# A change to a kernel

A Trainium2 kernel in raw Bass for eight cores. Each change is traced through the code before it is run; then its result is given, and at the end why.

## The inputs

From the reference program:

~~~python
D_MODEL = 1024
BATCH = 4
SEQ = 4096
DEPTH = 1
DEC_BATCH = 32
DEC_SEQ = 32
PAST_LEN = 2048
CHUNK = 64
Q_BLOCK = 128
PLE_DIM = 256
EPS = 1e-6
A_HEADS = D_MODEL // 128
A_DIM = 64
A_VDIM = 2 * A_DIM
R_HEADS = D_MODEL // 128
R_DK = 64
R_DV = 128
ROPE_BASE = 10000.0
D_FF = -(-8 * D_MODEL // (3 * 256)) * 256
IN_WIDTHS = (
    A_HEADS * 2 * A_DIM,
    A_HEADS * 2 * A_DIM,
    A_HEADS * A_VDIM,
    R_HEADS * R_DK,
    R_HEADS * R_DK,
    R_HEADS * R_DV,
    R_HEADS * R_DV,
    D_MODEL,
    D_MODEL,
)
IN_WIDTH = sum(IN_WIDTHS)
def setup_inputs(seed: int = 0) -> dict:
    key = jax.random.key(seed)
    ks = jax.random.split(key, 24)
    f32 = jnp.float32
    def nrm(k, shape, s):
        return jax.random.normal(k, shape, f32) * s
    def gain(k, shape):
        return 1.0 + 0.02 * jax.random.normal(k, shape, f32)
    return {
        "x_prompt": nrm(ks[0], (BATCH, SEQ, D_MODEL), 1.0),
        "x_sample": nrm(ks[1], (DEC_BATCH, DEC_SEQ, D_MODEL), 1.0),
        "cache_attn_k": nrm(ks[2], (DEPTH, DEC_BATCH, PAST_LEN, A_HEADS, 2 * A_DIM), 1.0),
        "cache_attn_v": nrm(ks[3], (DEPTH, DEC_BATCH, PAST_LEN, A_HEADS, A_VDIM), 1.0),
        "state_ret": nrm(ks[4], (DEPTH, DEC_BATCH, R_HEADS, R_DK, R_DV), 0.5),
        "p_prompt": nrm(ks[5], (DEPTH, BATCH, SEQ, PLE_DIM), 1.0),
        "p_sample": nrm(ks[6], (DEPTH, DEC_BATCH, DEC_SEQ, PLE_DIM), 1.0),
        "w_in": nrm(ks[7], (DEPTH, D_MODEL, IN_WIDTH), D_MODEL ** -0.5),
        "g_mix_norm": gain(ks[8], (DEPTH, D_MODEL)),
        "g_q_norm": gain(ks[9], (DEPTH, A_DIM)),
        "g_k_norm": gain(ks[10], (DEPTH, A_DIM)),
        "lam_q": nrm(ks[11], (DEPTH, 2, A_DIM), 0.1),
        "lam_k": nrm(ks[12], (DEPTH, 2, A_DIM), 0.1),
        "g_sub_norm": gain(ks[13], (DEPTH, A_VDIM)),
        "g_ret_norm": gain(ks[14], (DEPTH, R_HEADS, R_DV)),
        "w_o": nrm(ks[15], (DEPTH, D_MODEL, D_MODEL), D_MODEL ** -0.5),
        "g_ffn_norm": gain(ks[16], (DEPTH, D_MODEL)),
        "w_ff_gate": nrm(ks[17], (DEPTH, D_MODEL, D_FF), D_MODEL ** -0.5),
        "w_ff_up": nrm(ks[18], (DEPTH, D_MODEL, D_FF), D_MODEL ** -0.5),
        "w_ff_down": nrm(ks[19], (DEPTH, D_FF, D_MODEL), D_FF ** -0.5),
        "g_ple_norm": gain(ks[20], (DEPTH, D_MODEL)),
        "w_ple": nrm(ks[21], (DEPTH, PLE_DIM, D_MODEL), PLE_DIM ** -0.5),
        "w_ple_gate": nrm(ks[22], (DEPTH, D_MODEL, D_MODEL), D_MODEL ** -0.5),
    }
~~~

## The kernel

This version passes the check below. Parts that the changes do not touch are left out, as marked.

~~~python
import math
import numpy as np
from contextlib import ExitStack
import concourse.bass as bass
import concourse.mybir as mybir
from concourse.bass_utils import run_bass_kernel_spmd
F32 = mybir.dt.float32
BF16 = mybir.dt.bfloat16
AF = mybir.ActivationFunctionType
ALU = mybir.AluOpType
AX = mybir.AxisListType
D = 1024
NH = 8
# ... lines 14 to 18 left out
EPS = 1e-6
NOWN = 17
NOTH = 16
NLB = NOWN + NOTH
SAMP = 16
# ... lines 24 to 31 left out
def bc_rows(dram_ap_1d_tensor, offset, n, nparts=128):
    return bass.AP(dram_ap_1d_tensor, offset, [[0, nparts], [1, n]])
# ... lines 34 to 59 left out
def attention_tiles():
    tiles, n = [], 0
    halves = [(136 * h + HALF_FIRST + (HALF_STEP if h < NH - 1 else HALF_STEP_LAST) * c, h, c) for h in range(NH) for c in range(8)]
    def put_halves(upto):
        while halves and halves[0][0] <= upto:
            _, h, c = halves.pop(0)
# ... lines 66 to 70 left out
            tiles.extend(("P", h, i, g) for g in range(i + 1))
# ... lines 72 to 75 left out
def last_of_block(tile):
    kind, _, i, g = tile
# ... lines 78 to 82 left out
        if tiles[k][0] == "P":
# ... lines 84 to 89 left out
            items.append((("S",) + tiles[k], cost(k, "S")))
        if k >= AHEAD:
            items.append((("V",) + tiles[k - AHEAD], cost(k - AHEAD, "V")))
# ... lines 93 to 143 left out
HT_SLOTS = 2
# ... lines 145 to 150 left out
        kind = item[0]
        if kind in "OXY" and item[3] < 3 or kind == "V" and not last_of_block(item[1:]):
# ... lines 153 to 165 left out
    for at, item in order:
# ... lines 167 to 189 left out
GA_RING, R_RING, Q_RING = 12, 11, 11
# ... lines 191 to 199 left out
    at = {item: n for n, item in enumerate(TENSOR)}
# ... lines 201 to 217 left out
class Need:
    def __init__(self, e):
        self.e, self.met = e, {}
    def wait_ge(self, sem, count):
        if count > self.met.get(sem.name, 0):
            self.met[sem.name] = count
            self.e.wait_ge(sem, count)
def build_program():
    nc = bass.Bass("TRN2", target_bir_lowering=False)
    def din(name, shape, dt=F32):
        return nc.dram_tensor(name, list(shape), dt, kind="ExternalInput").ap()
    def dout(name, shape, dt=F32):
        return nc.dram_tensor(name, list(shape), dt, kind="ExternalOutput").ap()
    env = dict(nc=nc)
    for name, shape in [
            ("x_own", [NOWN * 128, D]), ("x_oth", [NOTH * 128, D]), ("p_own", [NOWN * 128, PLE]), ("ckT", [4, NH, 128, PAST]),
            ("cvp", [4, NH, 128, 16 * 128]), ("sr", [NH, 64, 4 * 128]), ("w_in", [NH, 128, 8 * 1024]), ("w_o", [D, D]),
            ("w_g", [D, DFF]), ("w_u", [D, DFF]), ("w_d", [DFF, D]), ("w_ple", [PLE, D]), ("w_pg", [D, D]), ("g_mix", [1, D]),
# ... lines 236 to 242 stand in the diff
        env[name] = dout(name, shape)
    env["hT_scr"] = nc.dram_tensor("hT_scr", [NLB, 128, 8 * 128], BF16).ap()
    with ExitStack() as top:
        def sb(stack, name, shape, dt=F32):
            return stack.enter_context(nc.sbuf_tensor(name, list(shape), dt))
        def sem(name):
            return top.enter_context(nc.semaphore(name))
        env.update(sem=sem, sb=sb, psum=top.enter_context(nc.psum_tensor("psum", [128, 4096], F32)),
                   ident=sb(top, "ident", [128, 128], BF16), epsT=sb(top, "epsT", [128, 1]),
                   mixT=sb(top, "mixT", [128, NH, NOWN * 128], BF16), W=sb(top, "W", [128, 2, 8, 1024], BF16), wo_in=sem("wo_in"))
# ... lines 253 to 260 left out
def norm_phase(st, nc, sem, sb, psum, ident, epsT, x_own, x_oth, g_mix, c_ident, hT_scr, **_):
    NX, NB = 6, 3
# ... lines 263 to 277 left out
    def pT(n):
        b = 4 + n % 4
        return psum[:, b * 512:(b + 1) * 512].bitcast(BF16)
    with nc.Block() as block:
# ... lines 282 to 331 left out
        def tensor_engine(e):
            q = Need(e)
            q.wait_ge(id_cast, 1)
            for n in range(N):
# ... lines 336 to 338 left out
                for kt in range(8):
                    mm = e.transpose(out=pT(n)[:, kt * 128:(kt + 1) * 128], in_=hb[:, n % NB, kt * 128:(kt + 1) * 128],
                                     identity=ident[:, :])
                mm.then_inc(hT_filled, 1)
        def gpsimd_engine(e):
            q = Need(e)
            for n, lb in enumerate(A_ORDER):
                q.wait_ge(hs_odd if n % 2 else hs_even, n // 2 + 1)
                e.dma_start(out=hT_scr[lb], in_=hs[:, n % NB, :]).then_inc(hs_out[n % NB], 16)
# ... lines 348 to 351 left out
        block.vector(vector_engine)
# ... lines 353 to 369 stand in the diff
    lex = sb(st, "lex", [128, 2])
# ... lines 371 to 373 left out
    KT = sb(st, "KT", [128, 2, NLB, 128], BF16)
    V = sb(st, "V", [128, 2, NLB, 130], BF16)
    QT = sb(st, "QTz", [128, Q_RING + 1, 2, 128], BF16)
# ... lines 377 to 383 stand in the diff
    ss = sb(st, "ss", [128, 6])
    lns = sb(st, "lns", [128, 6])
    rs = sb(st, "rs", [128, 6])
    knb = sb(st, "knb", [128, 2, 3, 128], BF16)
# ... lines 388 to 401 stand in the diff
    sg = sb(st, "sg", [128, 4, 128])
    GA = sb(st, "GA", [128, GA_RING + 1, 128])
    R = sb(st, "R", [128, R_RING + 1, 128])
# ... lines 405 to 411 stand in the diff
    el, ssu, lnu, rsu = [sb(st, n, [128, MERGE_RING]) for n in ("el", "ssu", "lnu", "rsu")]
# ... lines 413 to 416 left out
    def sems(*names):
        return [sem("B_" + n) for n in names]
    def slots(name, n):
# ... lines 420 to 426 stand in the diff
    proj_filled, proj_drained, x_filled, x_drained, S_done, AT_done = sems("proj_filled", "proj_drained", "x_filled", "x_drained", "S", "AT")
    s_filled, exp_done, pv_done, oa_drained = sems("s_filled", "exp", "pv", "oa_drained")
    lns_done, Lg_done, Ls_done, Sg_done, lnr_done, lnu_done = sems("lns", "Lg", "Ls", "Sg", "lnr", "lnu")
    sq_done, ss_done, rs_done, kn_done, knb_done, rt1_done, rt2_done, rot_done, kf_done, vr_done = sems(
        "sq", "ss", "rs", "kn", "knb", "rt1", "rt2", "rot", "kf", "vr")
    R_done = sem("B_R")
    sa_done, ga_done, sg_done, Sf_done, Sbf_done, ssr_done, rsr_done = sems(
        "sa", "ga", "sg", "Sf", "Sbf", "ssr", "rsr")
    l2r_done, lr_done, el_done, u_done, ssu_done, rsu_done, An_done, mixb_done = sems(
        "l2r", "lr", "el", "u", "ssu", "rsu", "An", "mixb")
# ... lines 437 to 443 stand in the diff
        return SHARED[(kind,) + divmod(u, NOWN)]
# ... lines 445 to 451 left out
    with nc.Block() as block:
        def sync_engine(e):
            q = Need(e)
            def fetch_hT(u):
# ... lines 456 to 459 left out
                e.dma_start(out=hT[:, u % HT_SLOTS, 0:n, :, :], in_=hT_scr[2 * t:2 * t + n].rearrange("b p (k c) -> p b k c", k=8)).then_inc(
                    ht_in[u % HT_SLOTS], 16)
# ... lines 462 to 473 stand in the diff
                if 1 <= u < NSTEP - HT_SLOTS + 1:
                    fetch_hT(u + HT_SLOTS - 1)
                if t == 3 and h:
                    q.wait_ge(x_drained, SHARED["MS", h - 1])
                    e.dma_start(out=ret_s[h - 1], in_=s0h[:, :, :].rearrange("d s e -> d (s e)")).then_inc(ret_s_out, 16)
                    q.wait_ge(Sf_done, 2 * h)
                    e.dma_start(out=ret_p[h - 1], in_=Sf[:, 1, :]).then_inc(ret_p_out, 16)
                if t == 3:
                    q.wait_ge(ret_s_out, 16 * h)
                    e.dma_start(out=s0h[:, :, :], in_=sr[h].rearrange("d (s e) -> d s e", s=4)).then_inc(s0_in, 16)
                q.wait_ge(kf_done, u + 1)
                e.dma_start(out=k_own[tok, h * 128:(h + 1) * 128], in_=kf[:, u % 2, :]).then_inc(k_out[u % 2], 16)
                q.wait_ge(proj_drained, fill_no("Y", h, t) + 1)
                e.dma_start(out=v_own[tok, h * 128:(h + 1) * 128], in_=zy[:, u % 2, 0:128]).then_inc(v_out[u % 2], 16)
            q.wait_ge(x_drained, SHARED["MS", NH - 1])
            e.dma_start(out=ret_s[NH - 1], in_=s0h[:, :, :].rearrange("d s e -> d (s e)")).then_inc(ret_s_out, 16)
# ... lines 490 to 496 left out
        def tensor_engine(e):
            q = Need(e)
            def project(kind, h, t, p):
# ... lines 500 to 505 left out
                for kt in (2 * p, 2 * p + 1):
                    mm = e.matmul(bank(b, 0, w), lhsT=hT[:, u % HT_SLOTS, 1 if kind == "O" else 0, kt, :], rhs=W[:, h % 2, kt, c0:c0 + w],
                                  start=(kt == 0), stop=(kt == 7))
                if p == 3:
                    mm.then_inc(proj_filled, 1)
            def hold_shared(item):
                q.wait_ge(x_drained, SHARED[item] - 1)
            def turn(h, t):
                u = 17 * h + t
                hold_shared(("T", h, t))
                q.wait_ge(knb_done, u + 1)
                for j in range(3 if t < SAMP else 2):
# ... lines 518 to 524 stand in the diff
                hold_shared(("R", h, t))
                if u < NSTEP:
# ... lines 527 to 536 stand in the diff
                    q.wait_ge(AT_done, v)
                    q.wait_ge(Sbf_done, v + 1)
                    if v % NOWN < SAMP:
# ... lines 540 to 556 stand in the diff
                b = SCORE_BANKS[n % len(SCORE_BANKS)]
                u = 17 * h + (i if kind == "P" else SAMP)
                q.wait_ge(exp_done, n - len(SCORE_BANKS) + 1)
                q.wait_ge(x_drained, shared("T", u))
# ... lines 561 to 568 stand in the diff
                else:
                    s = 32 * (i // 2)
                    queries = QT[:, slot(u, Q_RING), :, s:s + 32]
                    if g == 0:
                        q.wait_ge(kc_in[i % 2], 16 * (4 * h + i // 2 + 1))
                        for k in range(8):
# ... lines 575 to 582 stand in the diff
                end = ("E", h, i) if kind == "P" else ("E", h, SAMP, i)
                ob = sums_bank(end)
# ... lines 585 to 588 left out
                q.wait_ge(exp_done, n + 1)
                if kind == "P":
                    for k in range(2):
                        for m in range(2):
                            mm = e.matmul(bank(ob, m * 129, (m + 1) * 129), lhsT=PT[:, n % 4, k * 256 + m * 128:k * 256 + (m + 1) * 128],
# ... lines 594 to 613 stand in the diff
                hold_shared(("TM", blocks))
                for k, block_ in enumerate(blocks):
# ... lines 616 to 621 stand in the diff
                    project(*item)
                elif kind == "T":
# ... lines 624 to 628 left out
                elif kind == "S":
                    scores(*item[1:])
                elif kind == "V":
# ... lines 632 to 634 left out
        def scalar_engine(e):
# ... lines 636 to 638 left out
            def evict(kind, h, t):
# ... lines 640 to 647 left out
                if kind == "O":
                    e.activation(out=z[:, u % 2, ZO:ZO + 448], in_=bank(b, 0, 448), func=AF.Copy).then_inc(proj_drained, 1)
                elif kind == "X":
                    e.activation(out=z[:, u % 2, 0:512], in_=bank(b), func=AF.Copy)
                    e.activation(out=Eg[:, u % 2, 0:128], in_=bank(b, 0, 128), func=AF.Exp, scale=-1.0).then_inc(proj_drained, 1)
                else:
                    q.wait_ge(v_out[u % 2], 16 * (u // 2))
                    e.activation(out=zy[:, u % 2, :], in_=bank(b, 0, 256), func=AF.Copy)
                    e.activation(out=Eg[:, u % 2, 128:384], in_=bank(b, 256, 512), func=AF.Exp, scale=-1.0).then_inc(proj_drained, 1)
            def weights(kind, h, i, g):
                n = TILE[kind, h, i, g]
                w = tile_size(kind, g)
# ... lines 660 to 668 stand in the diff
                q.wait_ge(rs_done, u)
                q.wait_ge(kn_done, u)
                e.activation(out=lns[:, 0:n], in_=ss[:, 0:n], func=AF.Ln, scale=1.0 / 64, bias=epsT[:, :]).then_inc(lns_done, 1)
                q.wait_ge(lns_done, u + 1)
                e.activation(out=rs[:, 0:n], in_=lns[:, 0:n], func=AF.Exp, scale=-0.5).then_inc(rs_done, 1)
            def gate_logs(h, t):
# ... lines 675 to 677 left out
                e.activation(out=Eg[:, u % 2, :], in_=Eg[:, u % 2, :], func=AF.Ln, bias=one[:, :]).then_inc(Lg_done, 1)
            def gate_values(h, t):
                u = 17 * h + t
                q.wait_ge(Ls_done, u + 1)
                e.activation(out=Eg[:, u % 2, 128:384], in_=Eg[:, u % 2, 128:384], func=AF.Exp, scale=-1.0).then_inc(Sg_done, 1)
# ... lines 683 to 699 left out
            for item in ORDER:
# ... lines 701 to 712 left out
                    block_scale(*item[1:])
                elif kind == "S":
# ... lines 715 to 721 stand in the diff
            e.memset(one[:, :], 1.0)
            e.tensor_scalar(out=gsubs[:, :], in0=gsubs[:, :], scalar1=1.0 - LAM_INIT, scalar2=None, op0=ALU.mult).then_inc(gains_done, 1)
# ... lines 724 to 726 left out
            e.tensor_scalar(out=neglam[:, :], in0=ldif[:, :], scalar1=-LAM_INIT, scalar2=None, op0=ALU.add).then_inc(lam_done, 1)
            q.wait_ge(pads_set, 1)
            e.tensor_copy(out=V[:, 0, 1, 128:129], in_=ov[:, :])
            e.tensor_copy(out=V[:, 1, 1, 128:129], in_=ov[:, :]).then_inc(ov_set, 1)
            q.wait_ge(gains_done, 1)
            q.wait_ge(lam_done, 1)
            def heads_of(u, n, c0, w):
                return bass.AP(z, (u % 2) * 960 + c0, [[1920, 128], [192, n], [1, w]])
            def norms(h, t):
# ... lines 736 to 739 left out
                e.tensor_tensor(out=kn[:, 0:n, :], in0=src, in1=src, op=ALU.mult).then_inc(sq_done, 1)
                q.wait_ge(sq_done, u + 1)
                q.wait_ge(lns_done, u)
                e.tensor_reduce(out=ss[:, 0:2 * n], in_=kn[:, 0:n, :].rearrange("p j (c d) -> p (j c) d", c=2), axis=AX.X, op=ALU.add).then_inc(ss_done, 1)
            def normalise(h, t):
# ... lines 745 to 747 left out
                e.tensor_tensor(out=kn[:, 0:n, :].rearrange("p j (c d) -> p j c d", c=2),
                                in0=bass.AP(z, (u % 2) * 960 + ZQ, [[1920, 128], [192, n], [64, 2], [1, 64]]),
                                in1=bass.AP(rs, 0, [[6, 128], [2, n], [1, 2], [0, 64]]), op=ALU.mult).then_inc(kn_done, 1)
# ... lines 751 to 758 stand in the diff
                                in0=bass.AP(z, (u % 2) * 960 + ZQ + 128, [[1920, 128], [192, n], [32, 2], [1, 32]]),
# ... lines 760 to 770 stand in the diff
                q.wait_ge(sg_done, u - 1)
                e.tensor_tensor(out=sa[:, u % 2, :], in0=Eg[:, u % 2, 256:384], in1=z[:, u % 2, ZG:ZG + 128], op=ALU.mult).then_inc(sa_done, 1)
            def evict_turn(h, t):
                u = 17 * h + t
                q.wait_ge(x_filled, SHARED["T", h, t])
                if t < SAMP:
                    e.tensor_copy(out=KT[:, h % 2, 2 * t:2 * t + 2, :], in_=pT[:, 128:384].rearrange("p (b c) -> p b c", b=2))
                else:
# ... lines 779 to 804 stand in the diff
                q.wait_ge(x_filled, shared("R", v + 1))
                q.wait_ge(R_done, v - 1)
                e.tensor_copy(out=orb[:, v % 2, :], in_=pOR).then_inc(x_drained, 1)
            def retention_norm(v):
                q.wait_ge(x_drained, shared("R", v + 1))
                q.wait_ge(lnr_done, v - 1)
                q.wait_ge(ssr_done, v)
                e.scalar_tensor_tensor(out=junk[:, 0, :], in0=orb[:, v % 2, :], scalar=1.0, in1=orb[:, v % 2, :], op0=ALU.mult, op1=ALU.mult,
                                       accum_out=ssr[:, v % 2:v % 2 + 1]).then_inc(ssr_done, 1)
            def advance_streams(h):
# ... lines 815 to 821 stand in the diff
                q.wait_ge(pv_done, TILE[tile] + 1)
                b = sums_bank(item)
                if i == SAMP:
                    o = oas[:, :]
                    rows = slice(32 * (m // 2), 32 * (m // 2) + 32)
                    if m % 2 == 0:
                        e.tensor_copy(out=oas[rows, :], in_=psum[rows, b * 512:b * 512 + 258]).then_inc(oa_drained, 1)
                    else:
                        q.wait_ge(oa_drained, BLOCK_END["E", h, i, m - 1])
                        e.tensor_tensor(out=oas[rows, :], in0=psum[rows, b * 512:b * 512 + 258], in1=oas[rows, :], op=ALU.add).then_inc(
# ... lines 832 to 872 left out
            def evict_mix(blocks):
                q.wait_ge(x_filled, SHARED["TM", blocks])
                for k, (h, i) in enumerate(blocks):
                    mm = e.tensor_copy(out=mixT[:, h, i * 128:(i + 1) * 128], in_=pT[:, k * 128:(k + 1) * 128])
# ... lines 877 to 904 left out
        def gpsimd_engine(e):
# ... lines 906 to 911 left out
            def load_cache(n):
# ... lines 913 to 917 left out
                e.dma_start(out=Vc[:, half, :, 0:128],
                            in_=cvp[m, h, :, half * 1024:half * 1024 + 1024].rearrange("p (b d) -> p b d", b=8)).then_inc(vc_in[half], 16)
            def swing(h, t):
                u, n = 17 * h + t, 3 if t < SAMP else 2
                q.wait_ge(proj_drained, fill_no("X", h, t) + 1)
                q.wait_ge(rot_done, u - 1)
                e.tensor_tensor(out=rt2[:, u % 2, 0:n, :].rearrange("p j (a b) -> p j a b", a=2),
                                in0=bass.AP(z, (u % 2) * 960 + ZQ + 160, [[1920, 128], [192, n], [-32, 2], [1, 32]]),
                                in1=bass.AP(sinT, t * 192, [[NOWN * 192, 128], [64, n], [32, 2], [1, 32]]), op=ALU.mult).then_inc(rt2_done, 1)
            def key_out(h, t):
# ... lines 928 to 934 stand in the diff
                q.wait_ge(proj_drained, fill_no("Y", h, t) + 1)
                if h >= 2 and t in (0, SAMP):
                    q.wait_ge(pv_done, last_tile["P" if t == 0 else "C", h - 2] + 1)
                if u >= 4:
                    q.wait_ge(x_filled, shared("R", u - 3))
                own = 2 if t == SAMP else 0
                if t < SAMP:
                    e.tensor_copy(out=V[:, h % 2, 2 * t + 1, 0:128], in_=z[:, u % 2, ZOV:ZOV + 128])
                    e.tensor_scalar(out=vrp[:, u % 4, 1, :], in0=z[:, u % 2, ZOV + 128:ZOV + 256], scalar1=dec[:, 1, h:h + 1], scalar2=0.0,
                                    op0=ALU.mult, op1=ALU.add)
                else:
                    if h:
                        q.wait_ge(x_filled, SHARED["MS", h - 1])
                    for s in range(4):
                        e.tensor_scalar(out=vrs[:, s, :], in0=zy[:, u % 2, 128:256], scalar1=dec[:, 3 + s, h:h + 1], scalar2=0.0,
# ... lines 950 to 957 left out
            def branch_gate(h, t):
# ... lines 959 to 962 left out
                e.tensor_tensor(out=GA[:, slot(u, GA_RING), :], in0=Eg[:, u % 2, 128:256], in1=gsubs[:, :], op=ALU.mult).then_inc(ga_done, 1)
            def swish(h, t):
                u = 17 * h + t
                q.wait_ge(sa_done, u + 1)
                e.tensor_tensor(out=sg[:, u % 4, :], in0=sa[:, u % 2, :], in1=grns[:, h * 128:(h + 1) * 128], op=ALU.mult).then_inc(sg_done, 1)
            def gate_retention(v):
                q.wait_ge(x_drained, shared("R", v + 1))
# ... lines 970 to 972 left out
                e.tensor_tensor(out=R[:, slot(v, R_RING), :], in0=orb[:, v % 2, :], in1=sg[:, v % 4, :], op=ALU.mult).then_inc(R_done, 1)
            def state_copy(h, t):
                u = 17 * h + t
                if t == SAMP:
# ... lines 977 to 995 stand in the diff
                    swing(*item[1:])
# ... lines 997 to 1060 left out
    for _ in range(11):
# ... lines 1062 to 1077 left out
    for at, item in TENSOR_C:
        kind, b = item[0], item[-1]
# ... lines 1080 to 1111 left out
def output_phase(st, nc, sem, sb, psum, ident, epsT, mixT, W, wo_in, x_own, p_own, w_g, w_u, w_d, w_ple, w_pg, g_ffn, g_ple,
# ... lines 1113 to 1159 left out
    with nc.Block() as block:
# ... lines 1161 to 1216 left out
        def tensor_engine(e):
            q = Need(e)
            def out_project(b):
# ... lines 1220 to 1222 left out
                for n in range(2):
                    for hh in range(8):
                        mm = e.matmul(banks("P", k, n * 512, (n + 1) * 512), lhsT=mixT[:, hh, b * 128:(b + 1) * 128],
                                      rhs=Wo[:, hh, n * 512:(n + 1) * 512], start=(hh == 0), stop=(hh == 7))
                mm.then_inc(filled["P"][k % 2], 1)
            def turn(s, b):
# ... lines 1229 to 1231 left out
                for kt in range(8):
                    mm = e.transpose(out=banks("U", k).bitcast(BF16)[:, kt * 128:(kt + 1) * 128],
                                     in_=hb[:, (NOWN * s + b) % 2, kt * 128:(kt + 1) * 128], identity=ident[:, :])
                mm.then_inc(filled["U"][k % 2], 1)
            def gate_up(f, c):
# ... lines 1237 to 1239 left out
                for w, w_in_, ring in ((Wg, wg_in, "G"), (Wu, wu_in, "U")):
# ... lines 1241 to 1243 left out
                    for kt in range(8):
                        mm = e.matmul(banks(ring, k, 0, c1 - c0), lhsT=w[:, slab % 2, kt, (f % 2) * 128:(f % 2 + 1) * 128],
                                      rhs=hT2[:, kt, c0:c1], start=(kt == 0), stop=(kt == 7))
                    mm.then_inc(filled[ring][k % 2], 1)
            def down(g, b):
# ... lines 1249 to 1255 left out
                for n in range(2):
                    for fl in range(w):
                        mm = e.matmul(banks("P", k, n * 512, (n + 1) * 512), lhsT=actT[:, g % 2, fl, b * 128:(b + 1) * 128],
                                      rhs=Wd[:, g % 2, fl, n * 512:(n + 1) * 512], start=(fl == 0), stop=(fl == w - 1))
                mm.then_inc(filled["P"][k % 2], 1)
            def turn_ple(b):
# ... lines 1262 to 1264 left out
                for k2 in range(2):
                    mm = e.transpose(out=banks("U", k).bitcast(BF16)[:, k2 * 128:(k2 + 1) * 128],
                                     in_=pb[:, b % 2, k2 * 128:(k2 + 1) * 128], identity=ident[:, :])
                mm.then_inc(filled["U"][k % 2], 1)
            def ple_gate(b):
# ... lines 1270 to 1273 left out
                for n in range(2):
                    for kt in range(8):
                        mm = e.matmul(banks("P", k, n * 512, (n + 1) * 512), lhsT=hT2[:, kt, b * 128:(b + 1) * 128],
# ... lines 1277 to 1280 left out
                for n, ring in enumerate(("G", "G2")):
                    k = FILL_C[ring, "PG", b]
                    hold(q, "G", k)
                    for k2 in range(2):
                        mm = e.matmul(banks("G", k), lhsT=plT[:, b % 2, k2, :], rhs=Wple[:, k2, n * 512:(n + 1) * 512],
# ... lines 1286 to 1357 left out
                e.tensor_tensor(out=x1[:, b, :], in0=banks("P", k), in1=xt[:, b % 2, :], op=ALU.add).then_inc(drained["P"][k % 2], 1)
# ... lines 1359 to 1377 left out
                e.tensor_tensor(out=x1[:, b, :], in0=banks("P", k), in1=x1[:, b, :], op=ALU.add).then_inc(drained["P"][k % 2], 1)
# ... lines 1379 to 1384 left out
                    e.tensor_tensor(out=xt[:, b % 2, half], in0=banks("G", k), in1=xt[:, b % 2, half], op=ALU.mult).then_inc(
                        drained["G"][k % 2], 1)
# ... lines 1387 to 1404 left out
def _consts(p):
# ... lines 1406 to 1421 left out
    c["c_sin"] = np.ascontiguousarray(np.stack([-sin, sin], axis=-2).transpose(2, 0, 1, 3, 4))
    log_g = np.log1p(-np.exp2(-5.0 - np.arange(NH, dtype=np.float64)))
    kscale = 64 ** -0.5
    j = r.astype(np.float64)[:, None]
    dec = [np.exp(log_g * (255.0 - j)) * kscale, np.exp(log_g * (127.0 - j)) * kscale, np.exp(log_g * (31.0 - j % 32)) * kscale]
    dec += [np.where(r[:, None] // 32 == s, dec[2], 0.0) for s in range(4)]
    c["c_dec"] = np.stack(dec, axis=1).astype(f32)
    cat = np.stack([np.exp(-256.0 * log_g), np.exp(-32.0 * log_g)])
    c["c_cat"] = np.ascontiguousarray(np.broadcast_to(cat, (128, 2, NH))).astype(f32)
    epsr = [EPS * np.exp(-2.0 * log_g * (j + 1.0)), EPS * np.exp(-2.0 * log_g * (j % 32 + 1.0))]
    c["c_epsr"] = np.stack(epsr, axis=1).astype(f32)
    tri = (r[:, None] <= r[None, :])
    same = (r[:, None] // 32 == r[None, :] // 32)
    c["c_tri"] = np.stack([tri, tri & same], axis=1).astype(f32)
# ... lines 1436 to 1442 stand in the diff
    for h in range(NH):
        cols = [w[:, 5120 + h * 128: 5120 + (h + 1) * 128],
# ... lines 1445 to 1452 left out
        segs.append(np.concatenate(cols, axis=1).reshape(8, 128, 1024).transpose(1, 0, 2).reshape(128, 8 * 1024))
    return np.ascontiguousarray(np.stack(segs, axis=0))
def make_in_maps(inputs):
    f = lambda a: np.ascontiguousarray(np.asarray(a, dtype=np.float32))
    xp = f(inputs["x_prompt"]).reshape(4, 32, 128, D)
# ... lines 1458 to 1475 left out
    for c in range(8):
        b, p = c // 2, c % 2
        own = list(range(p, 32, 2))
# ... lines 1479 to 1490 left out
def assemble(results):
# ... lines 1492 to 1499 left out
    for c in range(8):
        b, p = c // 2, c % 2
        own = list(range(p, 32, 2))
# ... lines 1503 to 1522 left out
~~~

## The check

Each version is built for the chip and then run in the instruction-level simulator with its race detector on. The run must end, and the outputs must be finite and agree with the reference within bounds. A version can fail by a data race, a semaphore race, a deadlock, NaN or inf, wrong values, a read of memory that it has not written, or a refusal by the build. The simulator fills memory that was never written with NaN and refuses most reads of bytes that still belong to an earlier tile. The race detector takes semaphore waits and drains, with what follows from them, as order. Queue order serves between TensorE's matmuls and transposes, except in the row-tile case below; on another engine it does not order a compute instruction's write after an earlier compute instruction's read, whatever the distance. It also counts as data races, when nothing orders them, two engines on one PSUM bank and 32-partition quadrant, reads included; two matmuls from different row tiles of one tiling mode into one bank and quadrant; and two Pool instructions in which different Q7 cores both read or both write the same 16 partitions, the cores being counted from each operand's start partition. A wait on an engine's compute instruction covers its earlier compute instructions. Most reads of SBUF or PSUM bytes last written under another tensor's name are refused, padding included.

## Change 1, to the kernel above

~~~diff
--- before.py
+++ after.py
@@ -236,7 +236,7 @@
             ("g_ffn", [1, D]), ("g_ple", [1, D]), ("g_q", [1, 64]), ("g_k", [1, 64]), ("g_sub", [1, 128]), ("g_rn", [1, NH * 128]),
             ("lam_q", [1, 128]), ("lam_k", [1, 128]), ("c_ident", [128, 128]), ("c_cos", [128, NOWN, 3, 32]),
             ("c_sin", [128, NOWN, 3, 2, 32]), ("c_dec", [128, 7, NH]), ("c_cat", [128, 2, NH]), ("c_epsr", [128, 2, NH]),
-            ("c_tri", [128, 2, 128]), ("c_chn", [64, 4, NH]), ("c_ov", [128, 1]), ("c_mrow", [1, 256])]:
+            ("c_tri", [128, 2, 128]), ("c_chn", [64, 4, NH]), ("c_ov", [128, 1]), ("c_mrow", [128, 256]), ("c_smask", [128, 4])]:
         env[name] = din(name, shape)
     for name, shape in [("y_own", [NOWN * 128, D]), ("k_own", [NOWN * 128, D]), ("v_own", [NOWN * 128, D]),
                         ("ret_p", [NH, 64, 128]), ("ret_s", [NH, 64, 4 * 128])]:
@@ -353,17 +353,18 @@
         block.tensor(tensor_engine)
         block.gpsimd(gpsimd_engine)
 def attention_phase(st, nc, sem, sb, psum, ident, epsT, mixT, W, wo_in, w_o, ckT, cvp, sr, w_in, g_q, g_k, g_sub, g_rn, lam_q, lam_k, c_cos,
-                    c_sin, c_dec, c_cat, c_epsr, c_tri, c_chn, c_ov, c_mrow, k_own, v_own, ret_p, ret_s, hT_scr, **_):
+                    c_sin, c_dec, c_cat, c_epsr, c_tri, c_chn, c_ov, c_mrow, c_smask, k_own, v_own, ret_p, ret_s, hT_scr, **_):
     cosT = sb(st, "cosT", [128, NOWN, 3, 32])
     sinT = sb(st, "sinT", [128, NOWN, 3, 2, 32])
     dec = sb(st, "dec", [128, 7, NH])
     cat = sb(st, "cat", [128, 2, NH])
     epsr = sb(st, "epsr", [128, 2, NH])
-    tri = sb(st, "tri", [128, 2, 128])
+    tri = sb(st, "tri", [128, 2, 128], BF16)
     chn = sb(st, "chn", [64, 4, NH])
     ov = sb(st, "ov", [128, 1])
-    mrow = sb(st, "mrow", [1, 256], BF16)
-    G = sb(st, "G", [128, 6, 64])
+    mrow = sb(st, "mrow", [128, 256], BF16)
+    smask = sb(st, "smask", [128, 4])
+    G = sb(st, "G", [128, 3, 64])
     gsubs = sb(st, "gsubs", [128, 128])
     grns = sb(st, "grns", [128, NH * 128])
     lred = sb(st, "lred", [128, 2])
@@ -377,7 +378,7 @@
     KcT = sb(st, "KcT", [128, 2, PAST // 2], BF16)
     Vc = sb(st, "Vc", [128, 2, 8, 130], BF16)
     s0h = sb(st, "s0h", [64, 4, 128])
-    s0b = sb(st, "s0b", [64, 4, 128], BF16)
+    s0b = sb(st, "s0b", [128, 4, 128], BF16)
     z = sb(st, "z", [128, 2, 960])
     zy = sb(st, "zy", [128, 2, 256])
     kn = sb(st, "kn", [128, 3, 128])
@@ -388,14 +389,14 @@
     kf = sb(st, "kf", [128, 2, 128])
     rt1 = sb(st, "rt1", [128, 3, 64])
     rt2 = sb(st, "rt2", [128, 2, 3, 64])
-    rot = sb(st, "rot", [128, 4, 3, 64], BF16)
+    rot = sb(st, "rot", [128, 4, 256], BF16)
     vrp = sb(st, "vrp", [128, 4, 2, 128], BF16)
     vrs = sb(st, "vrs", [128, 4, 128], BF16)
-    trT = sb(st, "trT", [64, 3, 2, 128], BF16)
+    trT = sb(st, "trT", [128, 3, 2, 128], BF16)
     AT = sb(st, "AT", [128, 2, 128], BF16)
     S = sb(st, "S", [64, 128])
     Sf = sb(st, "Sf", [64, 2, 128])
-    Sbf = sb(st, "Sbf", [64, 2, 128], BF16)
+    Sbf = sb(st, "Sbf", [128, 2, 128], BF16)
     Eg = sb(st, "Eg", [128, 2, 384])
     one = sb(st, "one", [128, 1])
     sa = sb(st, "sa", [128, 2, 128])
@@ -405,7 +406,7 @@
     orb = sb(st, "orb", [128, 2, 128])
     ssr, lnr = [sb(st, n, [128, 2]) for n in ("ssr", "lnr")]
     rsr = sb(st, "rsr", [128, R_RING + 1])
-    PT = sb(st, "PT", [128, 4, 512], BF16)
+    PT = sb(st, "PT", [128, 4, 608], BF16)
     oa = sb(st, "oa", [128, 258])
     oas = sb(st, "oas", [128, 258])
     l2r, lr = [sb(st, n, [128, 1]) for n in ("l2r", "lr")]
@@ -420,7 +421,7 @@
         return [sem("B_%s%d" % (name, k)) for k in range(n)]
     consts_in, lprod_done, lred_done, lex_done, ldif_done, lam_done, gains_done, pads_set, ov_set = sems(
         "consts_in", "lprod", "lred", "lex", "ldif", "lam", "gains", "pads_set", "ov_set")
-    mrow_in = sem("B_mrow_in")
+    mrow_in, tri_in, rot_set = sem("B_mrow_in"), sem("B_tri_in"), sem("B_rot_set")
     w_got, kc_in, vc_in, k_out, v_out = [slots(n, 2) for n in ("w_in", "kc_in", "vc_in", "k_out", "v_out")]
     ht_in = slots("ht_in", HT_SLOTS)
     s0_in, ret_s_out, ret_p_out = sems("s0_in", "ret_s_out", "ret_p_out")
@@ -437,7 +438,9 @@
     def bank(b, c0=0, c1=512):
         return psum[:, b * 512 + c0:b * 512 + c1]
     pT = bank(4).bitcast(BF16)
-    pM, pAT, pOR, pMF, pMS = bank(4, 0, 128)[0:64, :], bank(4, 128, 256), bank(4, 256, 384), bank(4, 384, 512)[0:64, :], bank(4)[0:64, :]
+    pM, pAT, pOR, pMF, pMS = bank(4, 0, 128), bank(4, 128, 256), bank(4, 256, 384), bank(4, 384, 512), bank(4)
+    def rotated(u, j):
+        return rot[:, u % 4, 64 * j:64 * j + 128]
     merged = [item[1:] for item in ORDER if item[0] == "EN"]
     MERGE = {b: n for n, b in enumerate(merged)}
     def shared(kind, u):
@@ -462,12 +465,12 @@
             for u in range(HT_SLOTS):
                 fetch_hT(u)
             for dst, src in [(cosT[:, :, :, :], c_cos), (sinT[:, :, :, :, :], c_sin), (dec[:, :, :], c_dec), (cat[:, :, :], c_cat),
-                             (epsr[:, :, :], c_epsr), (tri[:, :, :], c_tri), (chn[:, :, :], c_chn), (ov[:, :], c_ov),
+                             (epsr[:, :, :], c_epsr), (chn[:, :, :], c_chn), (ov[:, :], c_ov), (smask[:, :], c_smask),
                              (gsubs[:, :], bc_rows(g_sub.tensor, 0, 128)), (grns[:, :], bc_rows(g_rn.tensor, 0, NH * 128)),
                              (kf[:, 0, :], bc_rows(lam_q.tensor, 0, 128)), (kf[:, 1, :], bc_rows(lam_k.tensor, 0, 128))]:
                 e.dma_start(out=dst, in_=src).then_inc(consts_in, 16)
-            for j in range(6):
-                e.dma_start(out=G[:, j, :], in_=bc_rows((g_q if j < 2 else g_k).tensor, 0, 64)).then_inc(consts_in, 16)
+            for j in range(3):
+                e.dma_start(out=G[:, j, :], in_=bc_rows((g_k if j else g_q).tensor, 0, 64)).then_inc(consts_in, 16)
             for u in range(NSTEP):
                 h, t = divmod(u, NOWN)
                 tok = slice(t * 128, (t + 1) * 128)
@@ -518,7 +521,7 @@
                     e.transpose(out=pT[:, j * 128:(j + 1) * 128], in_=knb[:, u % 2, j, :], identity=ident[:, :])
                 q.wait_ge(rot_done, u + 1)
                 for j in range(2):
-                    mm = e.transpose(out=pT[0:64, (3 + j) * 128:(4 + j) * 128], in_=rot[:, u % 4, j, :], identity=ident[:, :])
+                    mm = e.transpose(out=pT[:, (3 + j) * 128:(4 + j) * 128], in_=rotated(u, j), identity=ident[:, :])
                 mm.then_inc(x_filled, 1)
             def retention(h, t):
                 u = 17 * h + t
@@ -527,10 +530,10 @@
                     q.wait_ge(vr_done, u + 1)
                     if t < SAMP:
                         if t:
-                            e.matmul(pM, lhsT=rot[:, (u - 1) % 4, 1, :], rhs=vrp[:, (u - 1) % 4, 0, :], start=True, stop=False)
-                        e.matmul(pM, lhsT=rot[:, u % 4, 2, :], rhs=vrp[:, u % 4, 1, :], start=(t == 0), stop=True)
+                            e.matmul(pM, lhsT=rotated(u - 1, 1), rhs=vrp[:, (u - 1) % 4, 0, :], start=True, stop=False)
+                        e.matmul(pM, lhsT=rotated(u, 2), rhs=vrp[:, u % 4, 1, :], start=(t == 0), stop=True)
                     else:
-                        e.matmul(pMF, lhsT=rot[:, (u - 1) % 4, 1, :], rhs=vrp[:, (u - 1) % 4, 0, :], start=True, stop=True)
+                        e.matmul(pMF, lhsT=rotated(u - 1, 1), rhs=vrp[:, (u - 1) % 4, 0, :], start=True, stop=True)
                     mm = e.matmul(pAT, lhsT=trT[:, u % 3, 1, :], rhs=trT[:, u % 3, 0, :], start=True, stop=True)
                 if u:
                     v = u - 1
@@ -540,17 +543,16 @@
                         e.matmul(pOR, lhsT=AT[:, v % 2, :], rhs=vrp[:, v % 4, 0, :], start=True, stop=False)
                         mm = e.matmul(pOR, lhsT=trT[:, v % 3, 0, :], rhs=Sbf[:, v % 2, :], start=False, stop=True)
                     else:
+                        e.matmul(pOR, lhsT=AT[:, v % 2, :], rhs=vrp[:, v % 4, 0, :], start=True, stop=False, skip_group_check=True)
                         for s in range(4):
                             own = slice(32 * s, 32 * s + 32)
-                            e.matmul(pOR[own, :], lhsT=AT[:, v % 2, own], rhs=vrp[:, v % 4, 0, :], start=True, stop=False,
-                                     tile_position=(0, 32 * s))
-                            mm = e.matmul(pOR[own, :], lhsT=trT[:, v % 3, 0, own], rhs=s0b[:, s, :], start=False, stop=True,
-                                          tile_position=(0, 32 * s))
+                            mm = e.matmul(pOR[own, :], lhsT=trT[:, v % 3, 0, own], rhs=s0b[:, s, :], start=False, stop=(s == 3),
+                                          skip_group_check=True, tile_position=(0, 32 * s))
                 mm.then_inc(x_filled, 1)
             def stream_states(h):
                 u = 17 * h + SAMP
                 hold_shared(("MS", h))
-                e.matmul(pMS, lhsT=rot[:, u % 4, 1, :], rhs=vrs[:, :, :].rearrange("p s c -> p (s c)"), start=True, stop=True).then_inc(
+                e.matmul(pMS, lhsT=rotated(u, 1), rhs=vrs[:, :, :].rearrange("p s c -> p (s c)"), start=True, stop=True).then_inc(
                     x_filled, 1)
             def scores(kind, h, i, g):
                 n = TILE[kind, h, i, g]
@@ -561,8 +563,8 @@
                 if kind == "P":
                     queries = QT[:, slot(u, Q_RING), :, :].rearrange("p m q -> p (m q)")
                     if g == i:
-                        e.matmul(bank(b, 0, 256).rearrange("p (m q) -> p m q", m=2)[:, :, 0:64], lhsT=mrow[0:1, 0:128],
-                                 rhs=mrow[0:1, 128:256].rearrange("p (m q) -> p m q", m=2), start=True, stop=False, skip_group_check=True)
+                        e.matmul(bank(b, 0, 256).rearrange("p (m q) -> p m q", m=2)[:, :, 0:64], lhsT=mrow[:, 0:128],
+                                 rhs=mrow[:, 128:256].rearrange("p (m q) -> p m q", m=2), start=True, stop=False, skip_group_check=True)
                     for k in range(2):
                         mm = e.matmul(bank(b, k * 256, (k + 1) * 256), lhsT=KT[:, h % 2, 2 * g + k, :], rhs=queries,
                                       start=(k == 1 or g < i), stop=True, skip_group_check=True)
@@ -575,8 +577,7 @@
                             mm = e.matmul(bank(b, k * 64, (k + 1) * 64), lhsT=KcT[:, i % 2, k * 128:(k + 1) * 128], rhs=queries,
                                           start=True, stop=True)
                     else:
-                        mm = e.matmul(psum[s:s + 32, b * 512:b * 512 + 64], lhsT=KT[:, h % 2, 32, s:s + 32], rhs=queries, start=True,
-                                      stop=True, tile_position=(0, s))
+                        mm = e.matmul(bank(b, 0, 64), lhsT=KT[:, h % 2, 32, :], rhs=queries, start=True, stop=True)
                 mm.then_inc(s_filled, 1)
             def weigh(kind, h, i, g):
                 n = TILE[kind, h, i, g]
@@ -594,20 +595,13 @@
                                           rhs=V[:, h % 2, 2 * g + k, 0:129], start=(g == 0 and k == 0 and m == 0),
                                           stop=(g == i and k == 1 and m == 1), skip_group_check=True)
                 else:
-                    s = 32 * (i // 2)
-                    rows = slice(s, s + 32)
                     q.wait_ge(vc_in[i % 2], 16 * (4 * h + i // 2 + 1))
                     for k in range(8 if g == 0 else 1):
                         for m in range(2):
-                            c = k * 64 + m * 32
-                            out = psum[rows, ob * 512 + m * 129:ob * 512 + (m + 1) * 129]
-                            if g == 0:
-                                mm = e.matmul(out, lhsT=PT[:, n % 4, c:c + 32], rhs=Vc[:, i % 2, k, 0:129],
-                                              start=(k == 0 and m == 0), stop=(i % 2 == 0 and k == 7 and m == 1), skip_group_check=True,
-                                              tile_position=(0, s))
-                            else:
-                                mm = e.matmul(out, lhsT=PT[rows, n % 4, c:c + 32], rhs=V[rows, h % 2, 32, 0:129], start=False,
-                                              stop=(m == 1), skip_group_check=True, tile_position=(s, s))
+                            mm = e.matmul(bank(ob, m * 129, (m + 1) * 129), lhsT=PT[:, n % 4, k * 64 + m * 32:k * 64 + m * 32 + 128],
+                                          rhs=Vc[:, i % 2, k, 0:129] if g == 0 else V[:, h % 2, 32, 0:129],
+                                          start=(g == 0 and k == 0 and m == 0), stop=(g == i % 2 and k == 7 * (1 - g) and m == 1),
+                                          skip_group_check=True)
                 mm.then_inc(pv_done, 1)
             def turn_mix(blocks):
                 q.wait_ge(mixb_done, MERGE[blocks[-1]] + 1)
@@ -616,6 +610,7 @@
                     mm = e.transpose(out=pT[:, k * 128:(k + 1) * 128], in_=mixb[:, MERGE[block_] % MERGE_RING, :], identity=ident[:, :])
                 mm.then_inc(x_filled, 1)
             q.wait_ge(mrow_in, 16)
+            q.wait_ge(pads_set, 1)
             for item in TENSOR:
                 kind = item[0]
                 if kind in ("O", "X", "Y"):
@@ -660,9 +655,16 @@
                 b = SCORE_BANKS[n % len(SCORE_BANKS)]
                 q.wait_ge(s_filled, n + 1)
                 q.wait_ge(pv_done, n - 3)
-                rows = slice(0, 128) if w == 512 else slice(32 * (i // 2), 32 * (i // 2) + 32)
-                e.activation(out=PT[rows, n % 4, 0:w], in_=psum[rows, b * 512:b * 512 + w], func=AF.Exp,
-                             scale=0.125).then_inc(exp_done, 1)
+                q.wait_ge(pads_set, 1)
+                s = 32 * (i // 2)
+                if kind == "P":
+                    e.activation(out=PT[:, n % 4, 0:w], in_=bank(b, 0, w), func=AF.Exp, scale=0.125).then_inc(exp_done, 1)
+                elif g == 0:
+                    e.activation(out=PT[:, n % 4, s:s + w], in_=bank(b, 0, w), func=AF.Exp, scale=0.125).then_inc(exp_done, 1)
+                else:
+                    q.wait_ge(consts_in, 16 * 15)
+                    e.activation(out=PT[:, n % 4, s:s + w], in_=bank(b, 0, w), func=AF.Exp, scale=0.125,
+                                 bias=smask[:, i // 2:i // 2 + 1]).then_inc(exp_done, 1)
             def key_scales(h, t):
                 u, n = 17 * h + t, 6 if t < SAMP else 4
                 q.wait_ge(ss_done, u + 1)
@@ -715,7 +717,7 @@
                     weights(*item[1:])
         def vector_engine(e):
             q = Need(e)
-            q.wait_ge(consts_in, 16 * 18)
+            q.wait_ge(consts_in, 16 * 15)
             e.tensor_tensor(out=An[:, :], in0=kf[:, 0, :], in1=kf[:, 1, :], op=ALU.mult).then_inc(lprod_done, 1)
             q.wait_ge(lprod_done, 1)
             e.tensor_reduce(out=lred[:, :], in_=An[:, :].rearrange("p (c d) -> p c d", c=2), axis=AX.X, op=ALU.add).then_inc(lred_done, 1)
@@ -751,8 +753,9 @@
                 q.wait_ge(kn_done, u + 1)
                 if u >= 2:
                     q.wait_ge(x_filled, shared("T", u - 2))
-                e.tensor_tensor(out=knb[:, u % 2, 0:n, :], in0=kn[:, 0:n, :],
-                                in1=G[:, 0:2 * n, :].rearrange("p (j c) d -> p j (c d)", c=2), op=ALU.mult).then_inc(knb_done, 1)
+                e.tensor_tensor(out=knb[:, u % 2, 0:n, :].rearrange("p j (c d) -> p j c d", c=2),
+                                in0=kn[:, 0:n, :].rearrange("p j (c d) -> p j c d", c=2),
+                                in1=bass.AP(G, 0, [[192, 128], [64, n], [0, 2], [1, 64]]), op=ALU.mult).then_inc(knb_done, 1)
             def rotate(h, t):
                 u, n = 17 * h + t, 3 if t < SAMP else 2
                 e.tensor_tensor(out=rt1[:, 0:n, :].rearrange("p j (a b) -> p j a b", a=2),
@@ -760,11 +763,12 @@
                                 in1=bass.AP(cosT, t * 96, [[NOWN * 96, 128], [32, n], [0, 2], [1, 32]]), op=ALU.mult).then_inc(rt1_done, 1)
                 q.wait_ge(rt1_done, u + 1)
                 q.wait_ge(rt2_done, u + 1)
+                q.wait_ge(rot_set, 1)
                 if u >= 4:
                     q.wait_ge(x_filled, shared("R", u - 3))
                     if (u - 4) % NOWN == SAMP:
                         q.wait_ge(x_filled, SHARED["MS", (u - 4) // NOWN])
-                e.tensor_tensor(out=rot[:, u % 4, 0:n, :], in0=rt1[:, 0:n, :], in1=rt2[:, u % 2, 0:n, :], op=ALU.add).then_inc(rot_done, 1)
+                e.tensor_tensor(out=rot[:, u % 4, 0:64 * n].rearrange("p (j d) -> p j d", d=64), in0=rt1[:, 0:n, :], in1=rt2[:, u % 2, 0:n, :], op=ALU.add).then_inc(rot_done, 1)
             def gates(h, t):
                 u = 17 * h + t
                 q.wait_ge(Sg_done, u + 1)
@@ -779,26 +783,27 @@
                     e.tensor_copy(out=KT[:, h % 2, 32, :], in_=pT[:, 128:256])
                 for m in range(2):
                     e.tensor_copy(out=QT[64 * m:64 * m + 64, slot(u, Q_RING), m, :], in_=pT[64 * m:64 * m + 64, 0:128])
-                e.tensor_copy(out=trT[:, u % 3, :, :], in_=pT[0:64, 384:640].rearrange("p (j c) -> p j c", j=2)).then_inc(x_drained, 1)
+                e.tensor_copy(out=trT[0:64, u % 3, :, :], in_=pT[0:64, 384:640].rearrange("p (j c) -> p j c", j=2)).then_inc(x_drained, 1)
             def advance_state(h, t):
                 u = 17 * h + t
                 q.wait_ge(x_filled, SHARED["R", h, t])
                 if t == 0:
                     q.wait_ge(Sf_done, 2 * h)
                     q.wait_ge(Sbf_done, u)
-                    e.tensor_copy(out=S[:, :], in_=pM).then_inc(S_done, 1)
+                    e.tensor_copy(out=S[:, :], in_=pM[0:64, :]).then_inc(S_done, 1)
                 elif t < SAMP:
                     q.wait_ge(S_done, u)
                     q.wait_ge(Sbf_done, u)
-                    e.scalar_tensor_tensor(out=S[:, :], in0=S[:, :], scalar=chn[:, 0, h:h + 1], in1=pM, op0=ALU.mult,
+                    e.scalar_tensor_tensor(out=S[:, :], in0=S[:, :], scalar=chn[:, 0, h:h + 1], in1=pM[0:64, :], op0=ALU.mult,
                                            op1=ALU.add).then_inc(S_done, 1)
                 else:
                     q.wait_ge(ret_p_out, 16 * h)
-                    e.tensor_scalar(out=Sf[:, 0, :], in0=pMF, scalar1=chn[:, 2, h:h + 1], scalar2=None, op0=ALU.mult).then_inc(S_done, 1)
+                    e.tensor_scalar(out=Sf[:, 0, :], in0=pMF[0:64, :], scalar1=chn[:, 2, h:h + 1], scalar2=None, op0=ALU.mult).then_inc(S_done, 1)
                     q.wait_ge(S_done, u + 1)
                     e.scalar_tensor_tensor(out=Sf[:, 1, :], in0=S[:, :], scalar=chn[:, 1, h:h + 1], in1=Sf[:, 0, :], op0=ALU.mult,
                                            op1=ALU.add).then_inc(Sf_done, 2)
                 k = 1 if t == SAMP else 0
+                q.wait_ge(tri_in, 16)
                 e.scalar_tensor_tensor(out=AT[:, u % 2, :], in0=pAT, scalar=cat[:, k, h:h + 1], in1=tri[:, k, :], op0=ALU.mult,
                                        op1=ALU.mult).then_inc(AT_done if u else x_drained, 1)
             def evict_retention(v):
@@ -815,7 +820,7 @@
                 q.wait_ge(x_filled, SHARED["MS", h])
                 q.wait_ge(Sbf_done, 17 * h + 17)
                 e.scalar_tensor_tensor(out=s0h[:, :, :], in0=s0h[:, :, :], scalar=chn[:, 3, h:h + 1],
-                                       in1=pMS.rearrange("d (s c) -> d s c", s=4), op0=ALU.mult, op1=ALU.add).then_inc(x_drained, 1)
+                                       in1=pMS[0:64, :].rearrange("d (s c) -> d s c", s=4), op0=ALU.mult, op1=ALU.add).then_inc(x_drained, 1)
             def block_end(h, i, m=0):
                 item = ("E", h, i, m) if i == SAMP else ("E", h, i)
                 tile = ("P", h, i, i) if i < SAMP else ("C", h, m, m % 2)
@@ -928,7 +933,7 @@
                 u = 17 * h + t
                 q.wait_ge(kn_done, u + 1)
                 q.wait_ge(k_out[u % 2], 16 * (u // 2))
-                e.tensor_tensor(out=kf[:, u % 2, :], in0=kn[:, 1, :], in1=G[:, 2:4, :].rearrange("p c d -> p (c d)"),
+                e.tensor_tensor(out=kf[:, u % 2, :], in0=kn[:, 1, :], in1=G[:, 1:3, :].rearrange("p c d -> p (c d)"),
                                 op=ALU.mult).then_inc(kf_done, 1)
             def values(h, t):
                 u = 17 * h + t
@@ -977,19 +982,26 @@
                     q.wait_ge(s0_in, 16 * (h + 1))
                     if h:
                         q.wait_ge(x_filled, shared("R", 17 * h))
-                    e.tensor_copy(out=s0b[:, :, :], in_=s0h[:, :, :]).then_inc(Sbf_done, 1)
+                    e.tensor_copy(out=s0b[0:64, :, :], in_=s0h[:, :, :]).then_inc(Sbf_done, 1)
                     return
                 q.wait_ge(S_done, u + 1)
                 if u >= 2:
                     q.wait_ge(x_filled, shared("R", u - 1))
-                e.tensor_copy(out=Sbf[:, u % 2, :], in_=S[:, :]).then_inc(Sbf_done, 1)
+                e.tensor_copy(out=Sbf[0:64, u % 2, :], in_=S[:, :]).then_inc(Sbf_done, 1)
             e.dma_start(out=mrow[:, :], in_=c_mrow).then_inc(mrow_in, 16)
+            e.dma_start(out=tri[:, :, :], in_=c_tri).then_inc(tri_in, 16)
             for k in range(0, 8, 2):
                 load_weights(0, k)
             e.memset(V[:, :, :, 128:130], 1.0)
             e.memset(Vc[:, :, :, 128:130], 1.0)
+            e.memset(rot[:, :, :], 0.0).then_inc(rot_set, 1)
+            e.memset(trT[:, :, :, :], 0.0)
+            e.memset(Sbf[:, :, :], 0.0)
+            e.memset(s0b[:, :, :], 0.0)
+            e.memset(PT[:, :, :], 0.0)
             e.memset(QT[:, :, :, :], 0.0).then_inc(pads_set, 1)
             q.wait_ge(gains_done, 1)
+            q.wait_ge(pads_set, 1)
             for item in ORDER:
                 kind = item[0]
                 if kind == "SW":
@@ -1436,7 +1448,8 @@
     chn = np.stack([np.exp(256.0 * log_g), np.exp(128.0 * log_g), np.exp(-128.0 * log_g), np.exp(32.0 * log_g)])
     c["c_chn"] = np.ascontiguousarray(np.broadcast_to(chn, (64, 4, NH))).astype(f32)
     c["c_ov"] = np.full((128, 1), 1.0 if p == 1 else 0.0, dtype=f32)
-    c["c_mrow"] = np.concatenate([np.where(r >= 64, -30000.0, 0.0), np.ones(128)]).reshape(1, 256).astype(f32)
+    c["c_mrow"] = np.concatenate([np.outer(r == 0, np.where(r >= 64, -30000.0, 0.0)), np.outer(r == 0, np.ones(128))], axis=1).astype(f32)
+    c["c_smask"] = np.where(r[:, None] // 32 == np.arange(4), 0.0, -30000.0).astype(f32)
     return c
 def _perm_w_in(w):
     segs = []
~~~

### Trace

1. Hunks in order.
- Inputs: `c_mrow` grows to [128,256]; `c_smask` [128,4] is new.
- Allocations: `tri` becomes BF16, `mrow` gets 128 rows, `smask` is added, `G` shrinks 6→3 blocks. `s0b`, `trT`, `Sbf` get 128 partitions, `rot` becomes [128,4,256], `PT` 512→608 columns.
- Semaphores: `tri_in` and `rot_set` are added.
- PSUM views of bank 4 (`pM`, `pMF`, `pMS`) widen to 128 partitions; `rotated(u, j)` takes 128 columns.
- Sync: 12 constant loads plus 3 `G` loads.
- TensorE: full-height retention, state, mask, stream-score and stream-value matmuls; a `pads_set` wait at the start.
- ScalarE: `PT` written at column offset `s`, `smask` bias for g=1.
- VectorE: count 15, `G` broadcast, `rot_set` and `tri_in` waits, 64-row slices of the widened banks.
- Pool: `tri` load, five more memsets, its own `pads_set` wait, 64-row state copies.
- Host: new `c_mrow` and `c_smask`.

2. Constant count. The list holds cosT, sinT, dec, cat, epsr, chn, ov, smask, gsubs, grns and two kf halves: 12. With `for j in range(3)` that is 15, so `consts_in` ends at 240. Both printed waits are `16 * 15`, met only when every load has landed. The old total was 12+6=18, consistent.

3. `tri` and `mrow`. Both are fp32 in DRAM and BF16 in SBUF, and both DMAs are issued from Pool. The Trainium skill's DMA page ties a casting DMA to GpSimd, so they are legal. `tri` is read only after `q.wait_ge(tri_in, 16)`, `mrow` after `mrow_in` 16. The mask product now contracts over 128 rows of which only row 0 is nonzero: row 0 gives -30000 for keys r>=64 times ones, the rest gives zero. Both np.outer results are (128,128), joined to (128,256), matching the input.

4. `G`. Blocks are g_q, g_k, g_k. The AP `[[192,128],[64,n],[0,2],[1,64]]` gives head 0 g_q twice, heads 1 and 2 g_k twice, as the six-block layout did. `key_out` reads `G[:, 1:3, :]`, which is g_k, g_k. Right.

5. `rot`: can padding or stale columns enter a result? `rotated(u,2)` is columns 128:256. With n=3 columns 0:192 are written and 192:256 keep the zero memset. At SAMP n=2 writes 0:128, and `rotated(u,1)` reads 64:192, whose tail is stale but finite. These extra columns are stationary columns or transposed columns, so they land in output partitions 64..127. The reads are `pT[0:64, 384:640]`, `pM[0:64, :]`, `pMF[0:64, :]` and `pMS[0:64, :]`. The extra rows are never used. Slot reuse: u=4 waits retention of u=1, which is the last reader of slot 0 via `rotated(u - 1, 1)`; after SAMP the MS wait is kept.

6. Zero padding in contraction. `trT` rows 64:128 are memset, then only `trT[0:64]` is written; `Sbf` and `s0b` likewise. Thus pAT and pOR add zero products. Order of memset against writes: VectorE passes `pads_set` in its preamble before any eviction; Pool passes its own `q.wait_ge(pads_set, 1)` before the item loop; TensorE waits it before its first item. The `pads_set` increment sits on the last memset (QT), and the check counts a wait on a compute instruction as covering that engine's earlier compute instructions. `rot_set` is then merely additional. All Pool operands here start at partition 0, so the core mapping agrees.

7. Can these waits form a cycle? Pool reaches the memsets after mrow, tri and the first weight loads, and before `gains_done`. VectorE needs `pads_set`, then lets Pool go on with `gains_done`. No printed wait on TensorE precedes the memsets; the body of `load_weights` is left out and unchanged.

8. pOR at SAMP. One full matmul with start=True writes 128 partitions; then for s=0..3, start=False adds `trT[..., own]` times `s0b[:, s]` into rows 32s..32s+32. The PSUM page says first_mm clears the bank on the quadrants written and sets the columns' bits, so every quadrant accumulates. Each old matmul took only the columns `own` of AT, over the same 128 rows and with the same `vrp`, so the full product equals the four separate ones. All contract over 128 rows, hence row tile 0: no row-tile conflict, and queue order serves. Does stop only at s==3 trouble the group check? All five matmuls carry skip_group_check, and a pattern with stop only on the last region is already read back from the P sums.

9. Other starts in bank 4 now clear all quadrants. In `retention` the order is the pM pair, pAT, then the pOR group; no start falls between members of one group. At SAMP pMF is single. Good.

10. Stream scores g=1. `KT[:, h%2, 32, :]` against 64 query columns yields keys of all four streams by queries of one. ACT adds `smask[:, i//2]`: 0 for the stream's own 32 keys, -30000 elsewhere, so exp gives 0. The [128,1] fp32 bias is legal, and `consts_in` 240 precedes it.

11. `PT` offsets. i=0: s=0, columns 0:512; i=3: s=32, 32:544; i=7: s=96, 96:608, the exact end. For k=7,m=1 lhsT is columns 480:608. Output row s+r reads column c+s+r, which is score column c+r: correct for each k and m. Other rows take neighbouring or stale columns; are they ever uninitialised? PT was zeroed whole, later contents are finite exps, and `block_end` reads only the stream's rows. Reuse: `pv_done` n-3 covers tile n-4, so the wider read is finished before the overwrite.

12. Stop and start flags. Even i: g=0 stops at k=7,m=1. Odd i: g=0 never, g=1 at k=0,m=1. This matches the old flags. The start now clears all quadrants of `ob`, so would it damage or collide with another stream's unread sums? Each i is its own block with its own bank turn, and P blocks already write all quadrants of these banks. The bank wait sits in the left-out lines 585 to 588; nothing printed shows it to be per quadrant.

13. Space: PT +768, rot +512, tri -512, G -768, smask +16 bytes per partition, about 16 net; row-only widening costs nothing. The total cannot be formed from the printed lines.

14. Weighing. No fault follows from the printed lines. The riskiest access is the 128-column PT window over partly stale columns; the zero memset, the `pads_set` waits and the row-sliced eviction `psum[rows, ...]` close it. Residual doubt rests on the unseen bank wait and the tiny space growth. The version is expected to pass.

Verdict before the run: it passes the check (chance of passing: 86 in 100).

### Result

The version passed the check. It also gave the right result on a Trainium2 chip.

## Why change 1 passed

A near version failed with a data race:

~~~text
RaceCondition: Serialization hazard (Pool instruction with Q7 core 4 writing SBUF partitions 64-79 then Pool instruction with Q7 core 0 writing SBUF partitions 64-79): the earlier instruction is Pool instruction #46 and engine Pool is only synchronized with Pool instructions through #37 when the current instruction issues; two Q7 cores both reading, or both writing, the same 16 SBUF partitions at the same time can corrupt data and hang the Pool engine (seen on trn2 hardware). Make the Pool engine wait for the earlier instruction's completion before it issues the current one.
Earlier instruction:
[cut]
~~~

From that version to this one:

~~~diff
--- before.py
+++ after.py
@@ -996,10 +996,11 @@
             e.memset(Vc[:, :, :, 128:130], 1.0)
             e.memset(rot[:, :, :], 0.0).then_inc(rot_set, 1)
-            e.memset(trT[64:128, :, :, :], 0.0)
-            e.memset(Sbf[64:128, :, :], 0.0)
-            e.memset(s0b[64:128, :, :], 0.0)
+            e.memset(trT[:, :, :, :], 0.0)
+            e.memset(Sbf[:, :, :], 0.0)
+            e.memset(s0b[:, :, :], 0.0)
             e.memset(PT[:, :, :], 0.0)
             e.memset(QT[:, :, :, :], 0.0).then_inc(pads_set, 1)
             q.wait_ge(gains_done, 1)
+            q.wait_ge(pads_set, 1)
             for item in ORDER:
                 kind = item[0]
~~~

The place where the change could most easily have broken is the new Pool memset run. In a Pool compute instruction the Q7 cores are counted from the operand's start partition, and two cores writing the same 16 partitions with nothing between them is a race; that rule comes from the check and the message.

In the near version `e.memset(trT[64:128, :, :, :], 0.0)`, and the same for `Sbf` and `s0b`, start at partition 64, so core 0 writes 64-79. The full-height memsets around them start at 0, so core 4 writes 64-79. The message names exactly that order: core 4 first, then core 0, with Pool synchronized only through #37 while #46 is pending. The pair is likely the `rot` memset followed by the `trT[64:128` memset; the cut message does not name them.

Here every added memset starts at partition 0, so each core keeps its own 16 partitions throughout the run. `trT[:, :, :, :]` zeroes rows 0 to 63 as well. That overlaps the later 64-row writes to `trT`, `Sbf` and `s0b`, but `pads_set`, raised by the last memset, is waited for by VectorE's preamble and by Pool's added `q.wait_ge(pads_set, 1)` before the item loop. Whether this version would fail without that second wait was not run.

The trace in hindsight. The forecast was right. Step 6 decided it: "all Pool operands here start at partition 0, so the core mapping agrees", together with the `pads_set` waits; it touched the real risk in one clause without spelling out the rule.

Step 9 holds: at SAMP `pMF` takes the place of the pM pair, which the step itself adds later. Step 13's net is right: 768+512-512-768+16 = 16 bytes.

Step 7 is false in "VectorE needs `pads_set`, then lets Pool go on with `gains_done`": the printed preamble raises `gains_done` on the `gsubs` instruction, before VectorE waits for `pads_set`; no cycle follows either way. Steps 7 and 12 rested on left-out lines: the body of `load_weights` and the bank wait. The pass settles the doubt over the unseen bank wait and the space for this build.

To carry over. When a change adds Pool memsets or copies beside others, compare the start partitions of all their operands: a write starting at 64 after a full-height write starting at 0 puts two Q7 cores on the same partitions unless a Pool wait or an explicit Pool drain stands in between, and likewise for two reads.
